# A change to a kernel

A Trainium2 kernel in raw Bass. Each change is traced through the code before it is run; then its result is given, and at the end why.

## The inputs

From the reference program:

~~~python
D_MODEL = 1024
BATCH = 1
SEQ = 512
DEPTH = 2
MLA_HEADS = 8
MLA_NOPE = 64
MLA_ROPE = 32
MLA_V = 64
Q_LORA = 256
KV_LORA = 256
DIFF_HEADS = 4
DIFF_D = 64
D_FF = 4 * D_MODEL
MLA_WIDTH = MLA_HEADS * MLA_V
DIFF_WIDTH = DIFF_HEADS * 2 * DIFF_D
D_MIX = MLA_WIDTH + DIFF_WIDTH
OFF_CQ = 0
OFF_CKV = OFF_CQ + Q_LORA
OFF_KR = OFF_CKV + KV_LORA
OFF_DQ = OFF_KR + MLA_ROPE
OFF_DK = OFF_DQ + DIFF_HEADS * 2 * DIFF_D
OFF_DV = OFF_DK + DIFF_HEADS * 2 * DIFF_D
P_IN = OFF_DV + DIFF_HEADS * 2 * DIFF_D
Q_BLOCK = 128
ROPE_THETA = 10000.0
EPS = 1e-6
SUBLN_EPS = 1e-5
kernel_name = "hybrid_mla_diffattn_alibi_encoder"
_drawn_inputs = setup_inputs
def setup_inputs(seed: int = 0) -> dict:
    key = jax.random.key(seed)
    ks = jax.random.split(key, 18)
    f32 = jnp.float32
    L = DEPTH
    def w(k, shape, fan_in):
        return jax.random.normal(k, shape, f32) * (fan_in ** -0.5)
    def gain(k, shape):
        return 1.0 + 0.01 * jax.random.normal(k, shape, f32)
    return {
        "x": jax.random.normal(ks[0], (BATCH, SEQ, D_MODEL), f32),
        "w_in": w(ks[1], (L, D_MODEL, P_IN), D_MODEL),
        "g_mix": gain(ks[2], (L, D_MODEL)),
        "g_q": gain(ks[3], (L, Q_LORA)),
        "g_kv": gain(ks[4], (L, KV_LORA)),
        "w_uq": w(ks[5], (L, Q_LORA, MLA_HEADS * (MLA_NOPE + MLA_ROPE)), Q_LORA),
        "w_ukv": w(ks[6], (L, KV_LORA, MLA_HEADS * (MLA_NOPE + MLA_V)), KV_LORA),
        "lam_q1": 0.1 * jax.random.normal(ks[7], (L, DIFF_D), f32),
        "lam_k1": 0.1 * jax.random.normal(ks[8], (L, DIFF_D), f32),
        "lam_q2": 0.1 * jax.random.normal(ks[9], (L, DIFF_D), f32),
        "lam_k2": 0.1 * jax.random.normal(ks[10], (L, DIFF_D), f32),
        "g_sub": gain(ks[11], (L, 2 * DIFF_D)),
        "w_out": w(ks[12], (L, D_MIX, D_MODEL), D_MIX),
        "g_mlp": gain(ks[13], (L, D_MODEL)),
        "w_up": w(ks[14], (L, D_MODEL, D_FF), D_MODEL),
        "w_down": w(ks[15], (L, D_FF, D_MODEL), D_FF),
        "g_final": gain(ks[16], (D_MODEL,)),
    }
def setup_inputs(seed=0):
    import zlib
    import numpy as np
    out = dict(_drawn_inputs(seed))
    spreads = {}
    factors = {'g_mix': 5.301,
     'g_q': 8.0,
     'g_kv': 8.0,
     'lam_q2': 4.606,
     'g_sub': 26.975,
     'g_mlp': 5.051,
     'g_final': 32.244}
    for name, (base, spread) in spreads.items():
        noise = np.random.default_rng([zlib.crc32(name.encode()), seed]).standard_normal(out[name].shape)
        drawn = base * np.exp(spread * noise) if base else spread * noise
        out[name] = __import__('jax').numpy.asarray(drawn.astype(out[name].dtype))
    for name, factor in factors.items():
        out[name] = (out[name] * factor).astype(out[name].dtype)
    return out
~~~

## The kernel

This version passes the check below. Parts that the changes do not touch are left out, as marked.

~~~python
import math
from contextlib import ExitStack
import concourse.bass as bass
from concourse import mybir
F32 = mybir.dt.float32
F32R = mybir.dt.float32r
ALU = mybir.AluOpType
ACT = mybir.ActivationFunctionType
AX_X = mybir.AxisListType.X
P = 128
SEQ, D_MODEL, DEPTH = 512, 1024, 2
KD = D_MODEL // P
TT = SEQ // P
MLA_HEADS, NOPE, ROPE, MLA_V = 8, 64, 32, 64
LORA = 256
KC = LORA // P
DIFF_HEADS, DIFF_D = 4, 64
D_FF = 4 * D_MODEL
QK = NOPE + ROPE
DIFF_W = DIFF_HEADS * 2 * DIFF_D
OFF_CQ, OFF_CKV, OFF_KR = 0, LORA, 2 * LORA
OFF_DQ = OFF_KR + ROPE
OFF_DK = OFF_DQ + DIFF_W
OFF_DV = OFF_DK + DIFF_W
P_IN = OFF_DV + DIFF_W
EPS, SUBLN_EPS = 1e-6, 1e-5
ROPE_THETA = 10000.0
FC = 4
CHUNKS = D_FF // (FC * P)
BLK = 1024
NEGD = SEQ + (TT - 1) * P
C_TABQ, C_TABK, C_NEGD = 0, SEQ, 2 * SEQ
C_SIGN = C_NEGD + NEGD
C_INIT = C_SIGN + DEPTH
# ... lines 35 to 42 stand in the diff
SLOPES = [2.0 ** (-8.0 * (h + 1) / DIFF_HEADS) for h in range(DIFF_HEADS)]
DSTEPS = DIFF_HEADS * TT
MSTEPS = MLA_HEADS * TT
STEPS = DSTEPS + MSTEPS
LATENT_USES = ["cq0", "cq1", "ckv0", "ckv1", "kr"]
HEAD_USES = [f"{d}{g}" for g in range(DIFF_HEADS) for d in ("dk", "dq")]
# ... lines 49 to 54 left out
        for use in (f"dk{g}", f"dq{g}"):
# ... lines 56 to 58 left out
    for use, n in (("q0", 9), ("v0", 10), ("kp0", 11), ("v1", 13), ("q1", 15), ("v2", 16), ("q2", 17), ("v3", 19)):
# ... lines 60 to 80 left out
HALVES = list(range(KD // 2, KD)) + list(range(KD // 2))
OUTM_USES = [f"outm{j}" for j in HALVES]
def mlp_order():
    order = [("up", 0)]
    for c in range(CHUNKS):
        if c + 1 < CHUNKS:
            order.append(("up", c + 1))
        order.append(("down", c))
    return order
LAST = CHUNKS - 1
PRODUCTS = [("A11", "B11"), ("A12", "B21"), ("S2", "T2"), ("S1", "T1"), ("S3", "T3"), ("S4", "B22"), ("A22", "T4")]
NP = len(PRODUCTS)
# ... lines 93 to 99 stand in the diff
USES = EARLY_USES + OUTM_USES + MLP_USES
USE = {u: k for k, u in enumerate(USES)}
BANK = {}
for names, banks in ((LATENT_USES, (0, 1, 2, 3)), (FIRST_USES + SECOND_USES + FILL_USES, (1, 0)), (OUTM_USES, (1, 0, 2, 3)),
                     ([u for u in MLP_USES if u[:3] == "up0" or u[0] == "d"], (0, 1, 2, 3)),
                     ([u for u in MLP_USES if u[0] == "u" and u[:3] != "up0"], UP_BANKS)):
    for k, u in enumerate(names):
        BANK[u] = banks[k % len(banks)]
NTH = {}
BANK_USES = [0] * 8
# ... lines 110 to 112 left out
MISC = ["mix_c", "mix_b", "q_c", "q_b", "kv_c", "kv_b"]
# ... lines 114 to 116 left out
MISC_AT = {m: k for k, m in enumerate(MISC)}
BLOCKS = [(u, 0) for u in LATENT_USES] + [("dv", b) for b in range(TT)] + [(u, 0) for u in HEAD_USES]
BLOCKS += [("uq", 0), ("uq", 1), ("ukv", 0), ("ukv", 1)]
BLOCKS += [("outd", i) for i in range(TT)] + [("outm", i) for i in (2, 3, 0, 1)]
for kind, c in mlp_order():
    BLOCKS += [(f"{kind}{c}", i) for i in range(FC if kind == "up" or c == LAST else NP)]
BLOCK_AT = {b: k for k, b in enumerate(BLOCKS)}
NBLK = len(BLOCKS)
STAGES = 2
RING = 4
SLOTS = RING + 1
OUTD_AT, OUTM_AT = BLOCK_AT[("outd", 0)], BLOCK_AT[("outm", 2)]
SLOT = [b % RING if b < OUTD_AT else
        RING if b < OUTM_AT - 1 else
        (OUTM_AT + TT - 1 - NBLK) % RING if b < OUTM_AT else
        (b - NBLK) % RING for b in range(NBLK)]
def is_product(b):
    name, _ = BLOCKS[b]
# ... lines 135 to 149 left out
    before = [a for a in range(b) if slots[a] == slots[b]]
# ... lines 151 to 154 left out
def trunk(nc, x, w_in, g_mix, g_q, g_kv, w_uq, w_ukv, lam_q1, lam_k1, lam_q2, lam_k2,
          g_sub, w_out, g_mlp, w_up, w_down, g_final, cst, out):
    at_byte = [16512]
    def place(name, shape, dt, at=None):
        size = 4 * int(math.prod(shape[1:]))
        if at is None:
            at = at_byte[0]
            at_byte[0] += -(-size // 32) * 32
        return nc.alloc_sbuf_tensor_at(name, shape, dt, offset=at)
# ... lines 164 to 166 left out
    region = at_byte[0]
# ... lines 168 to 174 left out
    kb = 1024
    v_pack = place("v_pack", [P, TT, MLA_HEADS, 2, MLA_V], F32R, region - 24 * kb)
    q_pack = place("q_pack", [P, 2, 2, SEQ], F32R, region + 16 * kb)
    k_pack = place("k_pack", [P, 4, 2, SEQ], F32R, region + 24 * kb)
    half = SEQ // 2
    quad_hi = place("quad_hi", [P, NP, 2, half], F32R, region)
    quad_lo = place("quad_lo", [P, NP, 2, half], F32R, region + 14 * kb)
    raw = place("raw", [P, 2, FC, SEQ], F32, region + 28 * kb)
    hid_hi = place("hid_hi", [P, FC, SEQ], F32R, region + 36 * kb)
# ... lines 184 to 191 stand in the diff
    w_at = at_byte[0]
    w_hi = place("w_hi", [P, SLOTS, BLK], F32R)
    w_lo = place("w_lo", [P, SLOTS, BLK], F32R)
    pt_hi = place("pt_hi", [P, TT, SEQ], F32R)
    pt_lo = place("pt_lo", [P, TT, SEQ], F32R)
    scratch = at_byte[0] - 16 * kb
    ss = place("ss", [P, SEQ], F32, scratch)
    rb_c = place("rb_c", [P, SEQ], F32, scratch + 2 * kb)
    ck = place("ck", [P, SEQ], F32, scratch + 4 * kb)
    e_t = place("e_t", [P, 4, SEQ], F32)
    b11 = place("b11", [P, BLK], F32, scratch + 16 * kb)
    b12 = place("b12", [P, BLK], F32, scratch + 20 * kb)
    b21 = place("b21", [P, BLK], F32, scratch + 8 * kb)
    b22 = place("b22", [P, BLK], F32, scratch + 12 * kb)
    t1_w = place("t1_w", [P, BLK], F32, w_at + (SLOTS + RING) * 4 * BLK)
# ... lines 207 to 212 stand in the diff
    hid_lo = [place(f"hid_lo{i}", [P, SEQ], F32R, scratch + (2 + 2 * i) * kb) for i in range(FC - 1)]
    hid_lo.append(place(f"hid_lo{FC - 1}", [P, SEQ], F32R, at_byte[0] - 2 * kb))
    consts = place("consts", [P, C_W], F32)
    ident = place("ident", [P, P], F32)
    ones = place("ones", [P, P], F32)
    mhalf = place("mhalf", [P, TT], F32)
    rc = place("rc", [P, TT], F32)
    rs = place("rs", [P, TT], F32)
    rs_mix = place("rs_mix", [P, TT], F32)
    g_rows = place("g_rows", [P, P], F32, region + 16 * kb)
    g_cols = place("g_cols", [P, G_ROWS], F32)
    gsl = place("gsl", [P, DEPTH], F32)
    lam_r = place("lam_r", [4, 2, DIFF_D], F32, region + 17 * kb)
    lam_s = place("lam_s", [4, 4], F32)
# ... lines 227 to 232 stand in the diff
    sign = consts[0:4, C_SIGN:C_SIGN + DEPTH]
    with ExitStack() as ctx:
        bank = [ctx.enter_context(nc.psum_tensor(f"bank{b}", [P, SEQ], F32)) for b in range(8)]
        MISC_BANK, SC_BANKS, TR_BANKS, DV_BANKS = bank[5], bank[2:5], bank[6:8], [bank[2], bank[3], bank[6], bank[7]]
        X_BANKS = [bank[b] for b in (4, 5, 6, 7, 2, 3, 4, 5)]
        Y_BANKS = ([bank[b] for b in (4, 6, 7, 0)], [bank[b] for b in (1, 2, 3, 5)])
        per_layer, counters = {}, []
        def counter(name, per):
            sem = ctx.enter_context(nc.semaphore(name))
            per_layer[id(sem)] = per
            counters.append(sem)
            return sem
        def once(name):
            return ctx.enter_context(nc.semaphore(name))
# ... lines 247 to 249 left out
        proj_done = counter("proj_done", len(USES))
        bank_free = [counter(f"bank{b}_free", BANK_USES[b]) if BANK_USES[b] else None for b in range(8)]
        misc_done, misc_free = counter("misc_done", len(MISC)), counter("misc_free", len(MISC))
        u_hi_made, u_lo_made = counter("u_hi_made", 2 * KD), counter("u_lo_made", 2 * KD)
        sq_ready, ss_acc = counter("sq_ready", 2 * KD + 2 * KC), counter("ss_acc", 2 * KD + 2 * KC)
        pow_done = counter("pow_done", 4 + DIFF_HEADS)
# ... lines 256 to 269 left out
        o_hi_made, o_lo_made = counter("o_hi_made", KD), counter("o_lo_made", KD)
        hid_f = counter("hid_f", CHUNKS * FC)
        hid_hi_made, hid_lo_made = counter("hid_hi_made", FC), counter("hid_lo_made", FC)
        raw_full = {k: once(f"{k}_full") for k in ("B11", "B12", "B21", "B22")}
        t_made, s_made = counter("t_made", LAST * 4), counter("s_made", LAST * 4)
        qa_hi, qa_lo = counter("qa_hi", LAST * 2), counter("qa_lo", LAST * 2)
# ... lines 276 to 289 stand in the diff
            return bank_free[BANK[use]]
        def read_out(l, use):
            return freed(use), val(freed(use), l, NTH[use] + 1)
# ... lines 293 to 301 left out
        def product_at(c, p):
            return (c * NP + p) * 2
# ... lines 304 to 378 left out
        def _(sp):
            def load(l, b):
                name, i = BLOCKS[b]
                s = STAGE[b]
                dst = stage[:, s, :]
                if name == "dv":
                    src = w_in[l].rearrange("(k p) m -> p k m", p=P)[:, 2 * i:2 * i + 2, OFF_DV:P_IN]
                    dst = dst.rearrange("p (k m) -> p k m", k=2)
                elif name == "uq":
                    src = w_uq[l][i * P:(i + 1) * P, :]
                    dst = stage[:, s, 0:MLA_HEADS * QK]
                elif name == "ukv":
                    src = w_ukv[l][i * P:(i + 1) * P, :]
                elif name == "kr":
                    src = w_in[l].rearrange("(k p) m -> p k m", p=P)[:, :, OFF_KR:OFF_DQ]
                    dst = stage[:, s, 0:KD * ROPE].rearrange("p (k m) -> p k m", k=KD)
                elif name in ("outd", "outm"):
                    k0 = KD // 2 if name == "outd" else 0
                    src = w_out[l].rearrange("(k p) m -> p k m", p=P)[:, k0:k0 + TT, i * 256:(i + 1) * 256]
# ... lines 398 to 405 stand in the diff
                    else:
                        base = {"cq": OFF_CQ, "ckv": OFF_CKV, "dk": OFF_DK, "dq": OFF_DQ}[name[:-1]]
                        w, c0 = w_in, base + int(name[-1]) * P
                    src = w[l].rearrange("(k p) m -> p k m", p=P)[:, :, c0:c0 + P]
                    dst = dst.rearrange("p (k m) -> p k m", k=KD)
                sp.dma_start(dst, src).then_inc(stage_full[s], 16)
            def load_raw(l, c):
                if c == 0:
                    sp.wait_ge(proj_done, val(proj_done, l, USE[OUTM_USES[-1]] + 1))
                for k, name in enumerate(("B11", "B12", "B22", "B21")):
                    if c:
                        at = BLOCK_AT[(f"down{c - 1}", 0)]
                        sp.wait_ge(t_made, val(t_made, l, 4 * c))
                        for p in ((2,), (4,), (5,), (6,))[k]:
                            sp.wait_ge(w_hi_made, val(w_hi_made, l, at + p + 1))
                            sp.wait_ge(*low_ready(l, at + p))
# ... lines 422 to 430 left out
            for l in layers(sp):
                for b in LOADED[STAGES if l == 0 else 0:]:
                    if l == 0 and b == RING + 2:
                        sp.dma_start(consts[:, :], cst).then_inc(c_in, 16)
                    last = previous(b, STAGE)
# ... lines 436 to 441 stand in the diff
                        sp.wait_ge(krb_hi_made, val(krb_hi_made, l, 1))
                        sp.wait_ge(krb_lo_made, val(krb_lo_made, l, 1))
                        sp.dma_start(k_pack[NOPE:P, 1, :, :].bitcast(F32), k_pack[NOPE:P, 0, :, :].bitcast(F32)).then_inc(krb_copied, 16)
                        sp.wait_ge(misc_done, val(misc_done, l, MISC_AT[f"pv{DIFF_HEADS - 1}"] + 1))
                        for p in (2, 3):
# ... lines 447 to 455 stand in the diff
            nc.gpsimd.memset(ones[:, :], 1.0).then_inc(consts_made, 1)
            nc.gpsimd.memset(mhalf[:, :], -0.5).then_inc(consts_made, 1)
            pool.wait_ge(consts_made, 3)
            nc.gpsimd.affine_select(out=ident[:, :], in_=ident[:, :], compare_op=ALU.not_equal, fill=1.0,
# ... lines 460 to 466 left out
            nc.gpsimd.tensor_copy(w_hi[:, SLOT[1], :], stage[:, STAGE[1], :]).then_inc(w_hi_made, 1)
            def power(l, m, k, dst):
                pool.wait_ge(misc_free, val(misc_free, l, m + 1))
                nc.gpsimd.tensor_tensor(dst[:, :], rc[:, :], mhalf[:, :], ALU.pow).then_inc(pow_done, 1)
# ... lines 471 to 480 left out
            def out_low(l, b):
                pool.wait_ge(w_hi_made, val(w_hi_made, l, b + 1))
                hi, st, _ = block_parts(b)
# ... lines 484 to 523 left out
            for l in layers(pool):
# ... lines 525 to 545 left out
                for c in range(LAST):
                    products(l, c)
                for k, p in ((2, 2), (1, 3), (3, 4)):
                    pool.wait_ge(prod_read, val(prod_read, l, product_at(LAST - 1, p) + 2))
                    corner = corner_of[k]
                    nc.gpsimd.tensor_tensor(corner, corner, u2[:, :, :], ALU.add).then_inc(u2_added, 1)
# ... lines 552 to 565 stand in the diff
                act.wait_ge(*block_used(l, previous(b)))
                hi, st, parts = block_parts(b)
                for d, f, n in parts:
                    last = nc.scalar.activation(hi(w_hi, s)[:, :, d:d + n], st(r)[:, :, f:f + n], ACT.Copy)
                last.then_inc(w_hi_made, 1)
            def square(l, n, src):
                act.wait_ge(ss_acc, val(ss_acc, l, n - 1))
                nc.scalar.activation(tmp_s[:, n % 2, :], src, ACT.Square).then_inc(sq_ready, 1)
            def exp_diff(l, e):
                act.wait_ge(sc_free, val(sc_free, l, e + 1))
                t = e % 6
                nc.scalar.activation(e_slot(t), e_slot(t), ACT.Exp, scale=-1.0, bias=nmx[:, t:t + 1],
                                     accum_out=rsum[:, t:t + 1]).then_inc(e_ready, 1)
            def exp_mla(l, i):
# ... lines 580 to 585 left out
                nc.scalar.activation(e_t[:, t, :], SC_BANKS[e % 3][:, :], ACT.Exp, bias=nmx[:, t:t + 1],
                                     accum_out=rsum[:, t:t + 1]).then_inc(sc_free, 1)
# ... lines 588 to 597 left out
            def gen(l, use):
# ... lines 599 to 619 left out
                elif use[0] == "q":
                    hd = int(use[1:])
                    act.wait_ge(*read_out(l, use))
                    act.wait_ge(sc_done, val(sc_done, l, 2 * DSTEPS + TT * (hd - 1) if hd else 2 * (DSTEPS - TT)))
                    nc.scalar.activation(q_tile(hd)[0], tmp_y[:, 0, :], ACT.Copy).then_inc(q_hi_made, 1)
            def pv_out(l, g):
                act.wait_ge(misc_done, val(misc_done, l, MISC_AT[f"pv{g}"] + 1))
                if g < DIFF_HEADS:
                    act.wait_ge(o_lo_made, val(o_lo_made, l, g))
                    nc.scalar.activation(tmp_s[:, 0, :], MISC_BANK[:, :], ACT.Copy)
                    nc.scalar.activation(tmp_s[:, 1, :], MISC_BANK[:, :], ACT.Square).then_inc(misc_free, 1)
                else:
                    act.wait_ge(misc_free, val(misc_free, l, MISC_AT[f"pv{g}"]))
                    nc.scalar.activation(tmp_s[0:MLA_V, 1, :], MISC_BANK[MLA_V:P, :], ACT.Copy).then_inc(o_half, 1)
            def o_split(l, n, t):
                if n < DIFF_HEADS:
                    act.wait_ge(misc_free, val(misc_free, l, MISC_AT[f"sub{n}_b"] + 1))
                else:
                    act.wait_ge(misc_free, val(misc_free, l, MISC_AT[f"pv{2 * n - DIFF_HEADS + 1}"] + 1))
# ... lines 639 to 649 stand in the diff
                                     ).then_inc(u_hi_made, 1)
                square(l, j, h[:, j, :])
            def first_high(j):
                act.wait_ge(xt_done, j + 1)
                nc.scalar.activation(u_hi[:, j, :], X_BANKS[j][:, :], ACT.Copy, scale=cols(g_cols, G_MIX + j, 0, KD)
                                     ).then_inc(u_hi_made, 1)
            def first_copy(j):
                act.wait_ge(u_lo_made, val(u_lo_made, 0, j + 1))
                nc.scalar.activation(h[:, j, :], X_BANKS[j][:, :], ACT.Copy).then_inc(h_left, 1)
# ... lines 659 to 684 left out
            for l in layers(act):
# ... lines 686 to 742 left out
                for k, j in enumerate(HALVES):
                    if k % 2:
                        split(l, OUTM_AT + k // 2 + RING)
                    act.wait_ge(*read_out(l, f"outm{j}"))
# ... lines 747 to 751 left out
                for j in HALVES[KD // 2:]:
                    act.wait_ge(proj_done, val(proj_done, l, USE[OUTM_USES[-1]] + 1))
                    nc.scalar.activation(u_hi[:, j, :], h[:, j, :], ACT.Copy, scale=cols(g_cols, G_MLP + j, l, KD)
                                         ).then_inc(u_hi_made, 1)
                for k in range(KD // 2, KD):
                    square(l, KD + 2 * KC + k, h[:, HALVES[k], :])
                def hidden_high(c, k, src):
# ... lines 759 to 764 stand in the diff
                    if c >= 2:
                        act.wait_ge(qa_lo, val(qa_lo, l, 2 * (c - 1)))
                        act.wait_ge(qs_lo, val(qs_lo, l, 4 * (c - 1)))
                    act.wait_ge(*read_out(l, use))
                    if c < LAST:
                        nc.scalar.activation(raw[:, c % 2, i, :], y, ACT.Square).then_inc(hid_f, 1)
                        return
                    nc.scalar.activation(hid_hi[:, i, :], y, ACT.Square).then_inc(hid_hi_made, 1)
                    act.wait_ge(hid_hi_made, val(hid_hi_made, l, i + 1))
                    nc.scalar.activation(y, y, ACT.Square).then_inc(hid_f, 1)
                b = BLOCK_AT[("up0", 0)]
                for kind, c in mlp_order():
                    if kind == "up" and c:
                        act.wait_ge(hid_f, val(hid_f, l, c * FC))
                        act.wait_ge(prod_done, val(prod_done, l, product_at(c - 1, 0)))
                        nc.scalar.activation(quad_hi[:, 0:2].rearrange("p a k t -> p (a k) t"), raw[:, (c - 1) % 2, :, 0:half],
                                             ACT.Copy).then_inc(qa_hi, 1)
                        nc.scalar.activation(quad_hi[:, 2], a22(c - 1), ACT.Copy).then_inc(qa_hi, 1)
                        hidden_high(c - 1, "S1", s1[:, :, :])
                        hidden_high(c - 1, "S3", a21(c - 1))
                    for i in range(FC if kind == "up" or c == LAST else NP):
                        if b + RING < NBLK:
                            split(l, b + RING)
                        elif l + 1 < DEPTH:
                            split(l + 1, b + RING - NBLK)
# ... lines 790 to 806 stand in the diff
            def link(l, ins):
                chain[0] += 1
                ins.then_inc(chain_done, 1)
                dve.wait_ge(chain_done, val(chain_done, l, chain[0]))
            def split(l, b):
                s, r = SLOT[b], STAGE[b]
# ... lines 813 to 816 left out
                for d, f, n in parts:
                    dst = (hi(w_hi, s)[:, :, 2 * ROPE + d:2 * ROPE + d + n] if BLOCKS[b][0] == "kr"
# ... lines 819 to 829 left out
            def stat_col(l, m, count, eps):
                dve.wait_ge(misc_done, val(misc_done, l, m + 1))
                nc.vector.tensor_scalar(rc[:, :], MISC_BANK[:, 0:TT], 1.0 / count, eps, ALU.mult, ALU.add
                                        ).then_inc(misc_free, 1)
# ... lines 834 to 968 left out
            for l in layers(dve):
# ... lines 970 to 1091 left out
                for k, j in enumerate(HALVES):
# ... lines 1093 to 1096 left out
                    dve.wait_ge(proj_done, val(proj_done, l, USE[use] + 1))
                    nc.vector.tensor_tensor(h[:, j, :], h[:, j, :], bank[BANK[use]][:, :], ALU.add).then_inc(freed(use), 1)
# ... lines 1099 to 1102 left out
                for k in range(KD // 2, KD):
                    stream_low(l, k, HALVES[k])
                for k in range(KD // 2, KD):
# ... lines 1106 to 1111 stand in the diff
                                            quad_hi[:, 0:2].rearrange("p a k t -> p (a k) t").bitcast(F32), ALU.subtract
                                            ).then_inc(qa_lo, 1)
                    dve.wait_ge(qa_hi, val(qa_hi, l, 2 * c + 2))
                    nc.vector.tensor_tensor(quad_lo[:, 2], a22(c), quad_hi[:, 2].bitcast(F32), ALU.subtract
                                            ).then_inc(qa_lo, 1)
                def evict(c, p, hf):
                    n = c * NP + p
                    src = bank[PAIRS[n % 3][hf]][:, :]
# ... lines 1120 to 1130 stand in the diff
                    last.then_inc(prod_read, 1)
                b = BLOCK_AT[("up0", 0)]
                for kind, c in mlp_order():
                    if kind == "up" and c > 1:
                        quads_low(c - 1)
                    for i in range(FC if kind == "up" or c == LAST else NP):
                        if kind == "up":
                            use = f"up{c}_{i}"
                            dve.wait_ge(proj_done, val(proj_done, l, USE[use] + 1))
                            dve.wait_ge(hid_f, val(hid_f, l, c * FC + i - 1))
                            if c == LAST and i >= 2:
                                dve.wait_ge(hid_lo_made, val(hid_lo_made, l, i - 1))
                            nc.vector.scalar_tensor_tensor(out=tmp_y[:, i % 2, :], in0=bank[BANK[use]][:, :], scalar=0.0,
                                                           in1=rb[:, :], op0=ALU.max, op1=ALU.mult
                                                           ).then_inc(freed(use), 1)
                            if c == 1 and i == 0:
                                quads_low(0)
                        elif c < LAST:
                            evict(c, i, 0)
# ... lines 1150 to 1160 stand in the diff
                        if b + RING < NBLK:
                            if low_by(l, b + RING) == "dve":
                                split(l, b + RING)
# ... lines 1164 to 1170 stand in the diff
                            dve.wait_ge(hid_f, val(hid_f, l, c * FC + i + 1))
# ... lines 1172 to 1183 stand in the diff
                for t, ((a_hi, a_lo), (b_hi, b_lo)) in enumerate(terms):
                    for m, (a, b) in enumerate(((a_hi, b_hi), (a_hi, b_lo), (a_lo, b_hi))):
                        mm = nc.tensor.matmul(acc, a, b, start=first and t == 0 and m == 0,
                                              stop=last and t == len(terms) - 1 and m == 2)
                return mm
            def wtile(s, k, w=P):
                return w_hi[:, s, k * w:(k + 1) * w], w_lo[:, s, k * w:(k + 1) * w]
            def u(k):
                return u_hi[:, k, :], u_low(k)
            def stat_c(l, m, src=None):
                pe.wait_ge(misc_free, val(misc_free, l, m))
                for tt in range(TT):
                    mm = nc.tensor.matmul(MISC_BANK[:, tt:tt + 1], (ss[:, tt * P:(tt + 1) * P] if src is None
                                                                   else src[:, tt * P:(tt + 1) * P]),
                                          ones[:, 0:1], start=True, stop=True)
                mm.then_inc(misc_done, 1)
            def stat_b(l, m, k):
                pe.wait_ge(pow_done, val(pow_done, l, k + 1))
                pe.wait_ge(misc_free, val(misc_free, l, m))
                src = rs if k else rs_mix
                for tt in range(TT):
                    mm = nc.tensor.matmul(MISC_BANK[:, tt * P:(tt + 1) * P], src[:, tt:tt + 1].to_broadcast([P, P]), ident[:, :],
# ... lines 1206 to 1268 left out
            def block_ready(l, b):
                return (w_hi_made, val(w_hi_made, l, b + 1)), low_ready(l, b)
# ... lines 1271 to 1318 left out
            nc.tensor.transpose(bank[1][:, 0:G_MLP], g_rows[0:G_MLP, :], ident[0:G_MLP, 0:G_MLP]).then_inc(gt_done, 1)
            def first_turn(j):
# ... lines 1321 to 1324 left out
                for tt in range(TT):
                    mm = nc.tensor.transpose(X_BANKS[j][:, tt * P:(tt + 1) * P], xin[:, tt, j * P:(j + 1) * P], ident[:, :])
                mm.then_inc(xt_done, 1)
            def first_sum(part):
                for k in part:
                    pe.wait_ge(u_hi_made, val(u_hi_made, 0, k + 1))
                    for m, w in enumerate(wtile(SLOT[0], k)):
                        nc.tensor.matmul(bank[BANK["cq0"]][:, :], w, u_hi[:, k, :], start=(k == 0 and m == 0), stop=False)
            for j in range(4):
                first_turn(j)
            pe.wait_ge(gt_copied, 1)
            pe.wait_ge(gm_in, 16)
            pe.wait_ge(g_in, 80)
            nc.tensor.transpose(bank[1][:, 0:G_ROWS], g_rows[0:G_ROWS, :], ident[0:G_ROWS, 0:G_ROWS]).then_inc(gt_done, 1)
            pe.wait_ge(w_hi_made, val(w_hi_made, 0, 1))
            pe.wait_ge(*low_ready(0, 0))
            pe.wait_ge(*taken(0, "cq0"))
            first_sum(range(0, 2))
# ... lines 1343 to 1348 left out
            for k in range(KD):
                pe.wait_ge(u_lo_made, val(u_lo_made, 0, k + 1))
                mm = nc.tensor.matmul(bank[BANK["cq0"]][:, :], wtile(SLOT[0], k)[0], u_low(k), start=False, stop=k == KD - 1)
            mm.then_inc(proj_done, 1)
# ... lines 1353 to 1362 left out
            for l in layers(pe):
# ... lines 1364 to 1463 left out
                def up_sum(l, c, i, part):
# ... lines 1465 to 1469 left out
                    for k in part:
                        if c == 0:
                            pe.wait_ge(u_lo_made, val(u_lo_made, l, KD + k + 1))
                        mm = three(bank[BANK[use]][:, :], [(wtile(SLOT[BLOCK_AT[(f"up{c}", i)]], HALVES[k]), u(HALVES[k]))],
# ... lines 1474 to 1485 left out
                def product(l, c, p):
                    b = BLOCK_AT[(f"down{c}", p)]
                    high, low = block_ready(l, b)
# ... lines 1489 to 1493 left out
                    pe.wait_ge(*high)
                    pe.wait_ge(*low)
                    n = c * NP + p
                    if n == 2:
                        pe.wait_ge(misc_free, val(misc_free, l, MISC_AT["mlp_b"] + 1))
                    for hf in range(2):
                        if n >= 3:
# ... lines 1501 to 1506 stand in the diff
                def last_down(l, j):
                    use = f"down{LAST}_{j}"
                    at = BLOCK_AT[(f"down{LAST}", j // 2)]
                    high, low = block_ready(l, at)
                    pe.wait_ge(*high)
                    pe.wait_ge(*low)
                    pe.wait_ge(*taken(l, use))
                    pe.wait_ge(prod_read, val(prod_read, l, product_at(LAST - 1, NP - 2 if j < 2 else NP)))
# ... lines 1515 to 1563 stand in the diff
def shape_constants(np):
    f = np.float32
    pos = np.arange(SEQ, dtype=f)
# ... lines 1567 to 1570 left out
    scale = f(QK ** -0.5)
# ... lines 1572 to 1600 left out
~~~

## The check

Each version is built for the chip and then run in the instruction-level simulator with its race detector on. The run must end, and the outputs must be finite and agree with the reference within bounds. A version can fail by a data race, a semaphore race, a deadlock, NaN or inf, wrong values, a read of memory that it has not written, or a refusal by the build. The simulator fills memory that was never written with NaN and refuses most reads of bytes that still belong to an earlier tile.

## Change 1, to the kernel above

~~~diff
--- before.py
+++ after.py
@@ -35,8 +35,7 @@
 C_GSC = C_INIT + DEPTH
 C_W = C_GSC + DEPTH
 G_MIX, G_MLP = 0, DEPTH * KD
-G_FINAL = 2 * DEPTH * KD
-G_Q = G_FINAL + KD
+G_Q = 2 * DEPTH * KD
 G_KV = G_Q + DEPTH * KC
 G_SUB = G_KV + DEPTH * KC
 G_ROWS = G_SUB + DEPTH
@@ -93,7 +92,8 @@
 PAIRS = [(2, 3), (0, 1), (5, 7)]
 QUADS = ["A11", "A12", "A22", "S1", "S3", "S2", "S4"]
 SUMS = ["T1", "T3", "T2", "T4"]
-UP_BANKS, TURN_BANKS = (4, 6), (5, 7, 4, 6)
+UP_BANKS = (4, 6)
+ROW_BANKS, H_BANKS = (0, 1, 4, 6, 5, 7, 2, 3), (0, 1, 2, 3, 0, 1, 5, 7)
 MLP_USES = [f"{kind}{c}_{i}" for kind, c in mlp_order() if kind == "up" or c == LAST
             for i in range(FC if kind == "up" else KD)]
 EARLY_USES = LATENT_USES + FIRST_USES + SECOND_USES + FILL_USES
@@ -184,8 +184,7 @@
     s1 = place("s1", [P, 2, half], F32, region + 44 * kb)
     acc = place("acc", [P, TT, D_MODEL], F32, region + 46 * kb)
     xin = place("xin", [P, TT, D_MODEL], F32, region)
-    gh = place("gh", [P, KD, SEQ], F32, region - 32 * kb)
-    yout = place("yout", [P, TT, D_MODEL], F32, region + 32 * kb)
+    yout = place("yout", [P, TT, D_MODEL], F32, region - 32 * kb)
     c_hi = place("c_hi", [P, 2 * KC, SEQ], F32R)
     c_lo = place("c_lo", [P, 2 * KC, SEQ], F32R)
     stage = place("stage", [P, STAGES, BLK], F32)
@@ -207,6 +206,7 @@
     u2 = place("u2", [P, 2, SEQ], F32, w_at + RING * 4 * BLK)
     e_x = place("e_x", [P, 2, SEQ], F32, w_at + RING * 4 * BLK)
     tmp_s = place("tmp_s", [P, 2, SEQ], F32)
+    g_out = place("g_out", [P, D_MODEL], F32, at_byte[0] - 4 * kb)
     tmp_y = place("tmp_y", [P, 2, SEQ], F32)
     rb = place("rb", [P, SEQ], F32)
     krf = place("krf", [P, SEQ], F32)
@@ -227,6 +227,8 @@
     lam_b = place("lam_b", [P, DEPTH], F32)
     nmx = place("nmx", [P, 6], F32)
     rsum = place("rsum", [P, 6], F32)
+    ssq = place("ssq", [P, 2 * TT], F32)
+    mean_left = place("mean_left", [P, TT], F32)
     coefs = place("coefs", [P, 6], F32)
     tabq = consts[:, C_TABQ:C_TABQ + SEQ]
     tabk = consts[:, C_TABK:C_TABK + SEQ]
@@ -276,14 +278,16 @@
         qs_hi, qs_lo = counter("qs_hi", LAST * 4), counter("qs_lo", LAST * 4)
         prod_done, prod_read = counter("prod_done", LAST * NP * 2), counter("prod_read", LAST * NP * 2)
         u2_added = counter("u2_added", 3)
-        turn_done, turn_read = counter("turn_done", KD), counter("turn_read", KD)
+        h_turned, h_rows, rows_done, rows_added = (once(n) for n in ("h_turned", "h_rows", "rows_done", "rows_added"))
+        sq_summed, mean_made, rs_made, g_out_in = (once(n) for n in ("sq_summed", "mean_made", "rs_made", "g_out_in"))
+        left_made = once("left_made")
         chain_done = counter("chain_done", CHAIN)
         x_in = [once(f"x_in{j}") for j in range(KD // 2)]
         c_in, g_in, gm_in, lam_in, consts_made = once("c_in"), once("g_in"), once("gm_in"), once("lam_in"), once("consts_made")
         xt_done, gt_done, gt_copied = once("xt_done"), once("gt_done"), once("gt_copied")
         h_left, h_right = once("h_left"), once("h_right")
         lam_e, lam_m, lam_done = once("lam_e"), once("lam_m"), once("lam_done")
-        gh_made, yt_done, y_left, y_right, y_out = (once(n) for n in ("gh_made", "yt_done", "y_left", "y_right", "y_out"))
+        yg_made, y_left, y_right, y_out = (once(n) for n in ("yg_made", "y_left", "y_right", "y_out"))
         def val(sem, l, k):
             return (l + 1) * per_layer[id(sem)] + k
         def freed(use):
@@ -398,8 +402,14 @@
                     dst = dst.rearrange("p (k m) -> p k m", k=TT)
                 elif name.startswith("down"):
                     c = int(name[4:])
-                    src = w_down[l].rearrange("(k p) m -> p k m", p=P)[:, c * FC:(c + 1) * FC, i * 256:(i + 1) * 256]
-                    dst = dst.rearrange("p (k m) -> p k m", k=FC)
+                    w = w_down[l].rearrange("(k p) m -> p k m", p=P)
+                    if l + 1 < DEPTH:
+                        src = w[:, c * FC:(c + 1) * FC, i * 256:(i + 1) * 256]
+                        dst = dst.rearrange("p (k m) -> p k m", k=FC)
+                    else:
+                        f, d = c * FC + 2 * (i % 2), SEQ * (i // 2)
+                        src = w[:, f:f + 2, d:d + SEQ]
+                        dst = dst.rearrange("p (k m) -> p k m", k=2)
                 else:
                     if name.startswith("up"):
                         w, c0 = w_up, (int(name[2:]) * FC + i) * P
@@ -436,6 +446,9 @@
                     sp.wait_ge(w_hi_made, val(w_hi_made, l, last + 1))
                     sp.wait_ge(*low_ready(l if last >= 0 else l - 1, last % NBLK))
                     load(l, b)
+                    if l + 1 == DEPTH and BLOCKS[b] == ("up2", 0):
+                        sp.wait_ge(misc_done, val(misc_done, l, MISC_AT["mlp_c"] + 1))
+                        sp.dma_start(g_out[:, :], g_final.rearrange("(o d) -> o d", o=1).to_broadcast([P, D_MODEL])).then_inc(g_out_in, 16)
                     if BLOCKS[b][0][:2] == "up" and BLOCKS[b][0] != "up0" and BLOCKS[b][1] == 1:
                         load_raw(l, int(BLOCKS[b][0][2:]) - 1)
                     if b == OUTD_AT + 1:
@@ -447,9 +460,10 @@
                             sp.dma_start(k_pack[NOPE:P, p, :, :].bitcast(F32), k_pack[NOPE:P, 0, :, :].bitcast(F32)).then_inc(krb_copied, 16)
             for tt in range(TT):
                 sp.wait_ge(y_left, tt + 1)
+                sp.dma_start(out[0, tt * P:(tt + 1) * P, 0:SEQ], yout[:, tt, 0:SEQ]).then_inc(y_out, 16)
                 sp.wait_ge(y_right, tt + 1)
-                sp.dma_start(out[0, tt * P:(tt + 1) * P, :], yout[:, tt, :]).then_inc(y_out, 16)
-            sp.wait_ge(y_out, 16 * TT)
+                sp.dma_start(out[0, tt * P:(tt + 1) * P, SEQ:], yout[:, tt, SEQ:]).then_inc(y_out, 16)
+            sp.wait_ge(y_out, 32 * TT)
         @block.gpsimd
         def _(pool):
             nc.gpsimd.memset(ident[:, :], 0.0).then_inc(consts_made, 1)
@@ -552,14 +566,15 @@
                 if l + 1 < DEPTH:
                     for b in range(RING):
                         out_low(l + 1, b)
-            power(DEPTH, 0, 0, rs)
+            for tt in range(TT):
+                pool.wait_ge(mean_made, tt + 1)
+                nc.gpsimd.tensor_tensor(rs[:, tt:tt + 1], rc[:, tt:tt + 1], mhalf[:, tt:tt + 1], ALU.pow).then_inc(rs_made, 1)
         @block.scalar
         def _(act):
             act.dma_start(g_rows[G_MIX:G_MIX + DEPTH * KD, :], g_mix.rearrange("l (t p) -> (l t) p", p=P)).then_inc(gm_in, 16)
             for w, r0, n in ((g_mlp, G_MLP, DEPTH * KD), (g_q, G_Q, DEPTH * KC),
                              (g_kv, G_KV, DEPTH * KC), (g_sub, G_SUB, DEPTH)):
                 act.dma_start(g_rows[r0:r0 + n, :], w.rearrange("l (t p) -> (l t) p", p=P)).then_inc(g_in, 16)
-            act.dma_start(g_rows[G_FINAL:G_FINAL + KD, :], g_final.rearrange("(t p) -> t p", p=P)).then_inc(g_in, 16)
             def split(l, b):
                 s, r = SLOT[b], STAGE[b]
                 act.wait_ge(*staged(l, b))
@@ -639,11 +654,6 @@
                 nc.scalar.activation(t[0], tmp_s[:, 0, :], ACT.Copy).then_inc(o_hi_made, 1)
             def stream(l, j):
                 act.wait_ge(*stream_ready(l, j))
-                if l == DEPTH:
-                    square(l, j, h[:, j, :])
-                    nc.scalar.activation(gh[:, j, :], h[:, j, :], ACT.Copy, scale=g_cols[:, G_FINAL + j:G_FINAL + j + 1]
-                                         ).then_inc(gh_made, 1)
-                    return
                 if j == 0:
                     act.wait_ge(proj_done, val(proj_done, l - 1, USE[f"up{LAST}_{FC - 1}"] + 1))
                 nc.scalar.activation(u_hi[:, j, :], h[:, j, :], ACT.Copy, scale=cols(g_cols, G_MIX + j, l, KD)
@@ -759,6 +769,19 @@
                     q = QUADS.index(k)
                     act.wait_ge(s_made, val(s_made, l, c * 4 + q - 2))
                     nc.scalar.activation(quad_hi[:, q], src, ACT.Copy).then_inc(qs_hi, 1)
+                def h_row(g):
+                    d, tt = divmod(g, TT)
+                    act.wait_ge(h_turned, g + 1)
+                    nc.scalar.activation(acc[:, tt, d * SEQ:(d + 1) * SEQ], bank[H_BANKS[g]][:, :], ACT.Copy).then_inc(h_rows, 1)
+                def square_sum(g):
+                    d, tt = divmod(g, TT)
+                    act.wait_ge(rows_added, g + 1)
+                    nc.scalar.activation(h[:, g, :], acc[:, tt, d * SEQ:(d + 1) * SEQ], ACT.Square,
+                                         accum_out=ssq[:, g:g + 1]).then_inc(sq_summed, 1)
+                def scale_left(tt):
+                    act.wait_ge(rs_made, tt + 1)
+                    act.wait_ge(yg_made, TT + tt + 1)
+                    nc.scalar.activation(yout[:, tt, 0:SEQ], yout[:, tt, 0:SEQ], ACT.Copy, scale=rs[:, tt:tt + 1]).then_inc(y_left, 1)
                 def square_up(c, i):
                     use = f"up{c}_{i}"
                     y = tmp_y[:, i % 2, :]
@@ -790,17 +813,21 @@
                         b += 1
                         if kind == "up":
                             square_up(c, i)
+                        if kind == "up" and c == 1 and l + 1 == DEPTH:
+                            h_row(2 * i)
+                            h_row(2 * i + 1)
                         if kind == "up" and c and i == 1:
                             hidden_high(c - 1, "S2", a11(c - 1))
                             hidden_high(c - 1, "S4", a12(c - 1))
-                        if kind == "down" and c == LAST:
+                        if kind == "down" and c == LAST and l + 1 < DEPTH:
                             stream(l + 1, 2 * i)
                             stream(l + 1, 2 * i + 1)
-            act.wait_ge(pow_done, val(pow_done, DEPTH, 1))
-            for tt in range(TT):
-                act.wait_ge(yt_done, tt + 1)
-                nc.scalar.activation(yout[:, tt, D_MODEL // 2:], Y_BANKS[1][tt][:, :], ACT.Copy, scale=rs[:, tt:tt + 1]
-                                     ).then_inc(y_right, 1)
+                        elif kind == "down" and c == LAST:
+                            for g in (2 * i, 2 * i + 1):
+                                square_sum(g)
+                                if g > TT:
+                                    scale_left(g - TT - 1)
+            scale_left(TT - 1)
         @block.vector
         def _(dve):
             chain = [0]
@@ -1106,6 +1133,32 @@
                     add_square(l, KD + 2 * KC + k, False)
                 stat_col(l, MISC_AT["mlp_c"], D_MODEL, EPS)
                 stat_row(l, MISC_AT["mlp_b"], rb[:, :])
+                def row(g):
+                    d, tt = divmod(g, TT)
+                    part = acc[:, tt, d * SEQ:(d + 1) * SEQ]
+                    if g == 0:
+                        dve.wait_ge(u2_added, val(u2_added, l, 3))
+                        dve.wait_ge(prod_read, val(prod_read, l, product_at(LAST, 0)))
+                        dve.wait_ge(g_out_in, 16)
+                    dve.wait_ge(rows_done, g + 1)
+                    nc.vector.tensor_tensor(part, part, bank[ROW_BANKS[g]][:, :], ALU.add).then_inc(rows_added, 1)
+                    dve.wait_ge(rows_added, g + 1)
+                    nc.vector.tensor_tensor(yout[:, tt, d * SEQ:(d + 1) * SEQ], part, g_out[:, d * SEQ:(d + 1) * SEQ], ALU.mult
+                                            ).then_inc(yg_made, 1)
+                    dve.wait_ge(sq_summed, g + 1)
+                    if d == 0:
+                        nc.vector.tensor_scalar(mean_left[:, tt:tt + 1], ssq[:, g:g + 1], 1.0 / D_MODEL, EPS, ALU.mult, ALU.add
+                                                ).then_inc(left_made, 1)
+                        return
+                    dve.wait_ge(left_made, TT)
+                    nc.vector.scalar_tensor_tensor(out=rc[:, tt:tt + 1], in0=ssq[:, g:g + 1], scalar=1.0 / D_MODEL,
+                                                   in1=mean_left[:, tt:tt + 1], op0=ALU.mult, op1=ALU.add).then_inc(mean_made, 1)
+                    if tt:
+                        scale_right(tt - 1)
+                def scale_right(tt):
+                    dve.wait_ge(rs_made, tt + 1)
+                    dve.wait_ge(yg_made, TT + tt + 1)
+                    nc.vector.tensor_scalar(yout[:, tt, SEQ:], yout[:, tt, SEQ:], rs[:, tt:tt + 1], None, ALU.mult).then_inc(y_right, 1)
                 def quads_low(c):
                     dve.wait_ge(qa_hi, val(qa_hi, l, 2 * c + 1))
                     nc.vector.tensor_tensor(quad_lo[:, 0:2].rearrange("p a k t -> p (a k) t"), raw[:, c % 2, :, 0:half],
@@ -1120,11 +1173,13 @@
                     dve.wait_ge(prod_done, val(prod_done, l, 2 * n + hf + 1))
                     if n:
                         dve.wait_ge(prod_read, val(prod_read, l, 2 * n + hf - 1))
+                    if n == 0 and l + 1 == DEPTH:
+                        dve.wait_ge(h_rows, 2 * TT)
                     if c == LAST - 1 and p in (4, 5):
                         dve.wait_ge(u2_added, val(u2_added, l, p - 3))
                     for k, quad in enumerate(targets[p]):
                         dst = quad[:, hf, :]
-                        if c == 0 and (p == 0 or p == 3 or p == 4 and k == 1):
+                        if c == 0 and (quad is u2 if l + 1 == DEPTH else p == 0 or p == 3 or p == 4 and k == 1) and p != 2:
                             last = nc.vector.tensor_copy(dst, src)
                         else:
                             last = nc.vector.tensor_tensor(dst, dst, src, ALU.add)
@@ -1150,11 +1205,10 @@
                             evict(c, i, 1)
                         else:
                             for j in (2 * i, 2 * i + 1):
+                                if l + 1 == DEPTH:
+                                    row(j)
+                                    continue
                                 use = f"down{c}_{j}"
-                                dve.wait_ge(turn_done, val(turn_done, l, j + 1))
-                                nc.vector.tensor_tensor(h[:, j, :], h[:, j, :], bank[TURN_BANKS[j % TT]][:, :], ALU.add
-                                                        ).then_inc(turn_read, 1)
-                                dve.wait_ge(turn_read, val(turn_read, l, j + 1))
                                 dve.wait_ge(proj_done, val(proj_done, l, USE[use] + 1))
                                 nc.vector.tensor_tensor(h[:, j, :], h[:, j, :], bank[BANK[use]][:, :], ALU.add
                                                         ).then_inc(freed(use), 1)
@@ -1164,7 +1218,7 @@
                         elif l + 1 < DEPTH and low_by(l + 1, b + RING - NBLK) == "dve":
                             split(l + 1, b + RING - NBLK)
                         b += 1
-                        if kind == "down" and c == LAST:
+                        if kind == "down" and c == LAST and l + 1 < DEPTH:
                             stream(l + 1, 2 * i)
                             stream(l + 1, 2 * i + 1)
                         if kind == "up" and c == LAST:
@@ -1172,12 +1226,7 @@
                             nc.vector.tensor_tensor(hid_lo[i][:, :], tmp_y[:, i % 2, :], hid_hi[:, i, :].bitcast(F32),
                                                     ALU.subtract).then_inc(hid_lo_made, 1)
                 assert chain[0] == CHAIN, chain[0]
-            stat_col(DEPTH, 0, D_MODEL, EPS)
-            dve.wait_ge(pow_done, val(pow_done, DEPTH, 1))
-            for tt in range(TT):
-                dve.wait_ge(yt_done, tt + 1)
-                nc.vector.tensor_scalar(yout[:, tt, 0:D_MODEL // 2], Y_BANKS[0][tt][:, :], rs[:, tt:tt + 1], None, ALU.mult
-                                        ).then_inc(y_left, 1)
+            scale_right(TT - 1)
         @block.tensor
         def _(pe):
             def three(acc, terms, first, last):
@@ -1501,6 +1550,8 @@
                             pe.wait_ge(prod_read, val(prod_read, l, 2 * (n - 3) + hf + 1))
                         elif n < 2:
                             pe.wait_ge(*read_out(l, f"up0_{PAIRS[n][hf]}"))
+                        if n < 3 and l + 1 == DEPTH:
+                            pe.wait_ge(h_rows, (4, 6, 8)[n])
                         t = slice(hf * P, (hf + 1) * P)
                         three(bank[PAIRS[n % 3][hf]][:, :], [((quad_hi[:, q, k, t], quad_lo[:, q, k, t]), wtile(SLOT[b], k, SEQ))
                                                                  for k in range(2)], True, True).then_inc(prod_done, 1)
@@ -1515,49 +1566,64 @@
                     for t in range(FC):
                         pe.wait_ge(hid_lo_made, val(hid_lo_made, l, t + 1))
                         w = tuple(x[:, SLOT[at], t * 256 + (j % 2) * P:t * 256 + (j % 2 + 1) * P] for x in (w_hi, w_lo))
-                        mm = three(bank[BANK[use]][:, :], [(w, (hid_hi[:, t, :], hid_lo[t][:, :]))], t == 0, t == FC - 1)
-                    mm.then_inc(proj_done, 1)
+                        three(bank[BANK[use]][:, :], [(w, (hid_hi[:, t, :], hid_lo[t][:, :]))], t == 0, False)
                 def last_turn(l, j):
                     pe.wait_ge(prod_read, val(prod_read, l, product_at(LAST, 0)))
                     pe.wait_ge(u2_added, val(u2_added, l, 1 if j < TT else 3))
-                    if j >= TT:
-                        pe.wait_ge(turn_read, val(turn_read, l, j - TT + 1))
                     for tt in range(TT):
-                        mm = nc.tensor.transpose(bank[TURN_BANKS[j % TT]][:, tt * P:(tt + 1) * P], acc[:, tt, j * P:(j + 1) * P],
-                                                 ident[:, :])
-                    mm.then_inc(turn_done, 1)
+                        mm = nc.tensor.matmul(bank[BANK[f"down{LAST}_{j}"]][:, tt * P:(tt + 1) * P], acc[:, tt, j * P:(j + 1) * P],
+                                              ident[:, :], is_transpose=True, start=False, stop=tt == TT - 1)
+                    mm.then_inc(proj_done, 1)
+                def h_turn(g):
+                    d, tt = divmod(g, TT)
+                    if g < TT:
+                        pe.wait_ge(*read_out(l, f"up0_{g}"))
+                    elif g < TT + 2:
+                        pe.wait_ge(h_rows, g - TT + 1)
+                    else:
+                        pe.wait_ge(misc_free, val(misc_free, l, MISC_AT["mlp_b"] + 1))
+                    for k in range(TT):
+                        mm = nc.tensor.transpose(bank[H_BANKS[g]][:, k * P:(k + 1) * P], h[:, d * TT + k, tt * P:(tt + 1) * P], ident[:, :])
+                    mm.then_inc(h_turned, 1)
+                def last_row(l, g):
+                    d, tt = divmod(g, TT)
+                    if g in (2, 3):
+                        pe.wait_ge(*read_out(l, f"up{LAST}_{g}"))
+                    else:
+                        pe.wait_ge(prod_read, val(prod_read, l, product_at(LAST - 1, {0: 5, 2: 6, 3: 7}[g // 2])))
+                    for k in range(2):
+                        at = BLOCK_AT[(f"down{LAST}", 2 * d + k)]
+                        high, low = block_ready(l, at)
+                        pe.wait_ge(*high)
+                        pe.wait_ge(*low)
+                        for t in range(2):
+                            f = 2 * k + t
+                            pe.wait_ge(hid_lo_made, val(hid_lo_made, l, f + 1))
+                            r = slice(tt * P, (tt + 1) * P)
+                            mm = three(bank[ROW_BANKS[g]][:, :], [((hid_hi[:, f, r], hid_lo[f][:, r]), wtile(SLOT[at], t, SEQ))],
+                                       f == 0, f == FC - 1)
+                    mm.then_inc(rows_done, 1)
                 for kind, c in mlp_order()[1:]:
                     if kind == "up":
                         for i in range(FC):
                             up_sum(l, c, i, range(KD))
+                            if c == 1 and l + 1 == DEPTH:
+                                h_turn(2 * i)
+                                h_turn(2 * i + 1)
                     elif c < LAST:
                         for p in range(NP):
                             product(l, c, p)
+                if l + 1 == DEPTH:
+                    for g in range(2 * TT):
+                        last_row(l, g)
+                    continue
                 last_down(l, 0)
                 last_down(l, 1)
-                for j in range(0, KD, 2):
+                last_turn(l, 0)
+                last_turn(l, 1)
+                for j in range(2, KD):
+                    last_down(l, j)
                     last_turn(l, j)
-                    last_turn(l, j + 1)
-                    if j < KD - 2:
-                        last_down(l, j // 2 + 2)
-                for j in range(KD - 3, KD):
-                    last_down(l, j)
-            pe.wait_ge(turn_read, val(turn_read, DEPTH - 1, KD))
-            for b in range(4):
-                pe.wait_ge(bank_free[b], val(bank_free[b], DEPTH, 0))
-            for j in range(KD // 2):
-                pe.wait_ge(gh_made, j + 1)
-                for tt in range(TT):
-                    nc.tensor.transpose(Y_BANKS[0][tt][:, j * P:(j + 1) * P], gh[:, j, tt * P:(tt + 1) * P], ident[:, :])
-            pe.wait_ge(ss_acc, val(ss_acc, DEPTH, KD))
-            stat_c(DEPTH, 0)
-            pe.wait_ge(misc_free, val(misc_free, DEPTH, 1))
-            pe.wait_ge(gh_made, KD)
-            for tt in range(TT):
-                for j in range(KD // 2):
-                    mm = nc.tensor.transpose(Y_BANKS[1][tt][:, j * P:(j + 1) * P],
-                                             gh[:, KD // 2 + j, tt * P:(tt + 1) * P], ident[:, :])
-                mm.then_inc(yt_done, 1)
 OUT_SPLITS = dict(zip((21, 29, 37, 39, 41, 43, 45, 48), range(OUTD_AT, OUTM_AT + TT)))
 _INS = ["x", "w_in", "g_mix", "g_q", "g_kv", "w_uq", "w_ukv", "lam_q1", "lam_k1", "lam_q2", "lam_k2",
         "g_sub", "w_out", "g_mlp", "w_up", "w_down", "g_final"]
~~~

### Trace

1. Hunks in the diff's order.
 - `G_FINAL` goes and `G_Q = 2 * DEPTH * KD`, so the later rows of `g_rows`/`g_cols` shift.
 - `TURN_BANKS` goes; `ROW_BANKS` and `H_BANKS` arrive.
 - `gh` goes; `yout` moves to `region - 32 * kb`.
 - `g_out` is laid over `tmp_s`; `ssq` and `mean_left` are new.
 - `turn_done/read`, `gh_made` and `yt_done` go; `h_turned`, `h_rows`, `rows_done`, `rows_added`, `sq_summed`, `mean_made`, `rs_made`, `g_out_in`, `left_made` and `yg_made` arrive.
 - SP: new layout of the last layer's `down` weights, `g_out` load, half-row output DMAs.
 - Pool: a `pow` per column.
 - Activation queue: the `g_final` DMA into `g_rows` is removed; `h_row`, `square_sum` and `scale_left` are added.
 - DVE: `row`, `scale_right`, an `evict` gate and a copy/add rule.
 - PE: `last_turn` accumulates, `h_turn` and `last_row` are added, and the final transposes are removed.

2. Gain rows. Before: 16 + 16 + 8 + 4 + 4 + 2 = 50 rows. After: `G_Q` = 32, `G_KV` = 36, `G_SUB` = 40, `G_ROWS` = 42. The loading loop uses `r0:r0 + n` with the same names, so rows 0 to 41 are all written by `g_mix` (16), `g_mlp` (16), `g_q` (4), `g_kv` (4), `g_sub` (2). The transpose of `g_rows[0:G_ROWS, :]` therefore reads only written rows, provided its waits are right.

3. Those waits. Which DMAs raise `g_in`? The loop over `((g_mlp, ...), (g_q, ...), (g_kv, ...), (g_sub, G_SUB, DEPTH))` runs four times, each `.then_inc(g_in, 16)`: 16, 32, 48, 64. `g_mix` raises `gm_in` instead. The fifth was `act.dma_start(g_rows[G_FINAL:G_FINAL + KD, :], ...).then_inc(g_in, 16)`, reaching 80, and the diff deletes it.

4. Who waits on `g_in`? PE, in printed lines before its layer loop: `pe.wait_ge(gt_copied, 1)`, `pe.wait_ge(gm_in, 16)`, `pe.wait_ge(g_in, 80)`, then the transpose into `bank[1][:, 0:G_ROWS]` with `gt_done`. These lines lie in no hunk, so they keep the 80. Before, 80 = 5 × 16 matched exactly. After, the printed increments stop at 64.

5. Could something else supply the missing 16? `g_in` is created by `once("g_in")`, not as a per-layer counter. The `g_out` load raises `g_out_in`, not `g_in`, and it is issued at `("up2", 0)` of the last layer, far behind PE's start. The constants raise `c_in`. The x and lambda loads have their own names, `x_in` and `lam_in`. An increment in a left-out line cannot be read; but had one existed, the old total would have been 96 or more against a wait for 80, so the transpose could have started before one of the listed loads landed. The exact fit of five printed DMAs points to none.

6. Consequence. PE has done `first_turn(0..3)` and stops at the wait for 80. The semaphore rests at 64 after all four DMAs complete. The rest of the PE stream, including `first_sum`, never issues, so `proj_done` for `cq0` never comes and the other engines starve. The Trainium skill's page on debugging hangs lists an unsatisfiable set of semaphore waits as a usual cause of a kernel-level hang; this is one.

7. Remaining places: `yout`. It holds 4 × 1024 × 4 = 16 KiB at `region - 32 kb`, the span of the removed `gh`. `row` writes it after `rows_done`, raised by PE matmuls issued behind every `up_sum`. The Trainium skill's TensorE page says MATMULs complete in program order, so any PE operand reads there have ended. The owner of those bytes is in left-out lines.

8. `g_out` covers exactly the 4 KiB of `tmp_s` (2 × 512 × 4). SP waits `misc_done` for `mlp_c` first, whose matmul reads `ss` after the squares were summed; in the last layer `stream` is no longer called, so no printed later write to `tmp_s` appears. `row(0)` waits `g_out_in` 16 before the first read.

9. Banks of `h_turn`. g = 0 to 3 use banks 0 to 3 after the `up0_g` read; g = 4, 5 reuse banks 0, 1 after `h_rows` 1 and 2; g = 6, 7 use 5 and 7, after `misc_free` of `mlp_b`. Products n = 0, 1, 2 use (2, 3), (0, 1), (5, 7) and wait `h_rows` 4, 6, 8. These agree.

10. Banks of `last_row`. g = 0, 1 (banks 0, 1) wait for product 46's read, n % 3 = 1, through `product_at(LAST - 1, 5)`. g = 2, 3 (banks 4, 6) wait for `up7_2` and `up7_3`. g = 4, 5 (banks 5, 7) wait for product 47, and g = 6, 7 (banks 2, 3) for product 48. The weights also agree: block `2 * d + k` holds two row tiles 2k and 2k + 1 by 512 columns, as `wtile(..., t, SEQ)` reads.

11. `evict` in the last layer adds onto `acc` holding transposed `h`, and copies into `u2` only for p = 0. Whether `quad is u2` holds depends on `targets`, whose lines are left out. The gate `h_rows` 8 precedes the first add, and `h_row` runs in `up1`, ahead of `down0`, so no cycle appears there.

12. `last_turn` now accumulates an fp32 transpose with `start=False`. The skill's PSUM page denies accumulation to 1- and 2-byte transposes and says an fp32 transpose sets the written bits; it does not directly state that an fp32 one adds on trn2. This remains open, but it lies at the end of layer 0.

13. The tail: `rs` column tt is raised to its power after `mean_made` tt + 1, `scale_left`/`scale_right` wait `rs_made`, and SP awaits 32 × 4 on `y_out` from eight DMAs of 16. The counts meet.

14. Weighing. The open points in steps 11 and 12 can be met only after the prologue. The `g_in` wait is met first, holds on every schedule, and needs 80 where the printed lines deliver 64. The forecast is a hang in the prologue.

Verdict before the run: it deadlocks (chance of passing: 3 in 100).

### Result

The version deadlocked.

~~~text
DeadlockException: Deadlock detected!
simulate(): machine quiescent with 23 timeline(s) still parked — deadlock:
  core 0 I-129: parked on SemWait { wait: SyncWait { sync_type: semaphore, id: 103, ant_name: Some("w_lo_dve"), wait_mode: sem_ge_imm, wait_value: Some(2), wait_reg: None }, receive_overhead_ns: 0 }
  core 0 I-1561: parked on SemWait { wait: SyncWait { sync_type: semaphore, id: 186, ant_name: Some("xt_done"), wait_mode: sem_ge_imm, wait_value: Some(5), wait_reg: None }, receive_overhead_ns: 8 }
  core 0 I-3787: parked on SemWait { wait: SyncWait { sync_type: semaphore, id: 187, ant_name: Some("gt_done"), wait_mode: sem_ge_imm, wait_value: Some(2), wait_reg: None }, receive_overhead_ns: 7 }
[cut]
~~~

## Trying a fix

Step 6 of the trace found this fault. The message shows `gt_done` parked at 2, the second gain transpose that PE issues only after `pe.wait_ge(g_in, 80)`, and `xt_done` parked at 5, past the four turns PE made. Four loads give 64, so the wait must ask for 64.

~~~diff
--- before.py
+++ after.py
@@ -1384,5 +1384,5 @@
             pe.wait_ge(gt_copied, 1)
             pe.wait_ge(gm_in, 16)
-            pe.wait_ge(g_in, 80)
+            pe.wait_ge(g_in, 64)
             nc.tensor.transpose(bank[1][:, 0:G_ROWS], g_rows[0:G_ROWS, :], ident[0:G_ROWS, 0:G_ROWS]).then_inc(gt_done, 1)
             pe.wait_ge(w_hi_made, val(w_hi_made, 0, 1))
~~~

Four DMAs of 16 bring `g_in` to exactly 64, so the wait ends only when every row below `G_ROWS` has landed, and PE goes on to `gt_done` 2 and the later turns. The hang hid the rest of the change: the accumulating fp32 transpose in `last_turn`, the `quad is u2` rule and the reuse of `yout` bytes. The printed counts and banks agree, so a pass is more likely than not. Chance of passing: 77 in 100.

The patched version passed the check.

The pass confirms that the wait of 64 on `g_in` ends the stall and that no second fault shows in the simulator; the patched version was not run on a chip. The patch cures the fault and gives up no overlap and no part of the change. The forecast's "every row below `G_ROWS` has landed" is too wide for `g_in`: it covers rows 16 to 41, while rows 0 to 15 rest on `gm_in`.

## Why change 1 failed

The rule that decides the case is that a wait for at least a count ends only if the increments that can reach the semaphore add up to at least that count; it comes from the code and the message. Before the change, the fifth gain load supplied the last 16. A chip would hang too (not run): the Trainium skill's debugging page lists unsatisfiable semaphore waits among the causes of hangs.

The trace in hindsight. The forecast was right, by the real cause: steps 3 and 4 decided it.

Step 7 is partly false: "The owner of those bytes is in left-out lines". One owner is printed: `v_pack`, 4 × 8 × 2 × 64 × 4 bytes = 16 KiB from `region - 24 * kb`, overlaps the upper 8 KiB of `yout`.

Step 11's "copies into `u2` only for p = 0" rested on the left-out `targets`.

The patched version leaves the doubts of steps 11 and 12 unchanged and passes, so the simulator accepts both; whether an fp32 transpose accumulates on the chip was not run.

To carry over. When a change removes a DMA or any other instruction that raises a semaphore, add up the increments that remain and compare the sum with every wait on that semaphore, including waits in lines that the diff does not touch.
